# A change to a kernel

A Trainium2 kernel in raw Bass. Each change is traced through the code before it is run; then its result is given, and at the end why.

## The inputs

From the reference program:

~~~python
D_MODEL = 1024
BATCH = 1
SEQ = 1024
DEPTH = 2
GRID_W = 64
CTX_LEN = 256
EPS = 1e-6
F_GROUPS = 4
F_GDIM = 64
F_WIDTH = F_GROUPS * F_GDIM
NA_HEADS = 8
HEAD_DIM = 64
NA_WIDTH = NA_HEADS * HEAD_DIM
NA_WIN_R = 8
NA_WIN_C = 16
ATTN_SCALE = HEAD_DIM ** -0.5
ROPE_BASE = 10000.0
ROPE_HALF = HEAD_DIM // 2
ROPE_PER_AXIS = HEAD_DIM // 4
CONV_WIDTH = 256
CONV_K = 3
N_BRANCH = 3
COL_F = 0
COL_Q = COL_F + F_WIDTH
COL_K = COL_Q + NA_WIDTH
COL_V = COL_K + NA_WIDTH
COL_CX = COL_V + NA_WIDTH
COL_CB = COL_CX + CONV_WIDTH
COL_CC = COL_CB + CONV_WIDTH
COL_G = COL_CC + CONV_WIDTH
IN_WIDTH = COL_G + N_BRANCH * D_MODEL
N_EXPERTS = 16
N_GROUPS = 4
EXPERTS_PER_GROUP = N_EXPERTS // N_GROUPS
TOPK_GROUPS = 1
TOP_K = 2
D_EXPERT = 512
MOE_BLOCK = 128
kernel_name = 'hybrid_fourier_na_conv_grouped_moe_dit'
_drawn_inputs = setup_inputs
def setup_inputs(seed: int = 0) -> dict:
    key = jax.random.key(seed)
    ks = jax.random.split(key, 24)
    D = D_MODEL
    def nrm(k, shape, scale):
        return jax.random.normal(k, shape, jnp.float32) * scale
    return {
        'x': nrm(ks[0], (BATCH, SEQ, D), 1.0),
        'c': nrm(ks[1], (BATCH, D), 1.0),
        'ctx': nrm(ks[2], (BATCH, CTX_LEN, D), 1.0),
        'c_ctx': nrm(ks[3], (D,), 1.0),
        'ada_w': nrm(ks[4], (DEPTH, D, 6 * D), 0.5 * D ** -0.5),
        'ada_b': nrm(ks[5], (DEPTH, 6 * D), 0.02),
        'norm1_g': 1.0 + nrm(ks[6], (DEPTH, D), 0.05),
        'w_in': nrm(ks[7], (DEPTH, D, IN_WIDTH), D ** -0.5),
        'qn_g': 1.0 + nrm(ks[8], (DEPTH, HEAD_DIM), 0.05),
        'kn_g': 1.0 + nrm(ks[9], (DEPTH, HEAD_DIM), 0.05),
        'rpb': nrm(ks[10], (DEPTH, NA_HEADS, 2 * NA_WIN_R - 1, 2 * NA_WIN_C - 1), 0.2),
        'conv_w': nrm(ks[11], (DEPTH, CONV_K, CONV_WIDTH), CONV_K ** -0.5),
        'w_f': nrm(ks[12], (DEPTH, F_WIDTH, D), F_WIDTH ** -0.5),
        'w_na': nrm(ks[13], (DEPTH, NA_WIDTH, D), NA_WIDTH ** -0.5),
        'w_cv': nrm(ks[14], (DEPTH, CONV_WIDTH, D), CONV_WIDTH ** -0.5),
        'w_o': nrm(ks[15], (DEPTH, D, D), D ** -0.5),
        'norm2_g': 1.0 + nrm(ks[16], (DEPTH, D), 0.05),
        'router_w': nrm(ks[17], (D, N_EXPERTS), D ** -0.5),
        'router_b': nrm(ks[18], (N_EXPERTS,), 0.01),
        'w1': nrm(ks[19], (DEPTH, N_EXPERTS, D, D_EXPERT), D ** -0.5),
        'w3': nrm(ks[20], (DEPTH, N_EXPERTS, D, D_EXPERT), D ** -0.5),
        'w2': nrm(ks[21], (DEPTH, N_EXPERTS, D_EXPERT, D), D_EXPERT ** -0.5),
    }
def setup_inputs(seed=0):
    import zlib
    import numpy as np
    out = dict(_drawn_inputs(seed))
    spreads = {}
    factors = {'qn_g': 5.909, 'kn_g': 5.512, 'rpb': 6.499}
    for name, (base, spread) in spreads.items():
        noise = np.random.default_rng([zlib.crc32(name.encode()), seed]).standard_normal(out[name].shape)
        drawn = base * np.exp(spread * noise) if base else spread * noise
        out[name] = __import__('jax').numpy.asarray(drawn.astype(out[name].dtype))
    for name, factor in factors.items():
        out[name] = (out[name] * factor).astype(out[name].dtype)
    return out
~~~

## The kernel

This version passes the check below. Parts that the changes do not touch are left out, as marked.

~~~python
import concourse.bass as bass
from concourse import mybir
from contextlib import ExitStack
import numpy as np
F32 = mybir.dt.float32
F32R = mybir.dt.float32r
I32 = mybir.dt.int32
ALU = mybir.AluOpType
ACT = mybir.ActivationFunctionType
AX = mybir.AxisListType
P = 128
D = 1024
# ... lines 13 to 18 left out
KD = D // P
# ... lines 20 to 40 left out
DE = 512
# ... lines 42 to 58 left out
A_H = A_X + NT * D
A_ATT = A_H + NT * D
# ... lines 61 to 64 left out
A_W13 = A_H
# ... lines 66 to 68 left out
    def __init__(self, sem, base=0):
        self.sem, self.base, self.n = sem, base, 0
# ... lines 71 to 76 left out
def hybrid_backbone(nc, a, out):
    with ExitStack() as es:
# ... lines 79 to 93 left out
        state = dict(
# ... lines 95 to 97 left out
            h2_rows=nc.dram_tensor("h2_rows", [TOK + P, D], F32).ap(),
            acc=nc.dram_tensor("acc", [TOK + P, D], F32).ap(),
            q_rows=nc.dram_tensor("q_rows", [TOK, NAW], F32).ap(),
            k_rows=nc.dram_tensor("k_rows", [TOK, NAW], F32).ap(),
            x_rows=nc.dram_tensor("x_rows", [TOK, D], F32).ap(),
# ... lines 103 to 111 left out
        def sem(name):
            n = names["used"]
            names["used"] += 1
            assert n < STAGE_SEMS
            return stage_semaphores.enter_context(
                nc.semaphore(f"{name}_{names['stage']}", num=sets[names["stage"] % 2][n]))
# ... lines 118 to 130 left out
        def place(at, *dims, dtype=F32):
            skip = at % 8
            start, n = at - skip, int(np.prod(dims)) + skip
            assert start + n <= ARENA
            if (start, n, dtype) not in placed:
                kind = "part" if dtype == F32R else "place"
                placed[start, n, dtype] = nc.alloc_sbuf_tensor_at(f"{kind}_{start}_{n}", [P, n], dtype,
                                                                  offset=arena_base + 4 * start)
            return shaped(placed[start, n, dtype][:, skip:n], dims)
# ... lines 140 to 142 left out
        state["sem"], state["place"], state["clear_last"] = sem, place, clear_last
# ... lines 144 to 156 left out
PLAN_EXPERT = 0
# ... lines 158 to 177 left out
def apart(eng, passed):
    eng.sem_inc(passed, 1)
# ... lines 180 to 184 left out
        sem = s["sem"]
# ... lines 186 to 189 left out
        layer, chunk = divmod(self.chunks[i], self.CH)
# ... lines 191 to 223 left out
        layer, chunk = divmod(self.chunks[i], self.CH)
# ... lines 225 to 233 left out
def norm_row(s, v, w):
    return s["place"]((A_ATT + 3072, w_rows_at()[1][1])[w] + v * D, D)
# ... lines 236 to 241 left out
def arrive_and_project(s, layer, last):
    nc, sem, place, part, vec, mod, banks = (s[k] for k in ("nc", "sem", "place", "part", "vec", "mod", "banks"))
    HI, LO, U = part(A_H, NT, KD, P), part(A_X, NT, KD, P), place(A_U, NT, F_WIDTH)
    X, XN = place(A_H, NT, D), place(A_X, NT, D)
# ... lines 246 to 255 left out
    pick, gain1 = place(at + 1024, 4, P), place(at + 1536, D)
    at += 3072
    gain, shift, g2 = ([norm_row(s, v, w) for w in range(2)] for v in range(3))
    junk = place(at + 2 * D, D)
# ... lines 260 to 304 left out
    if layer == 0:
        weights = [place(a, KD, 512) for a in (raw_at[Q], hi_at[Q], hi_at[V], A_X + 4 * D)]
# ... lines 307 to 317 left out
    with nc.Block() as block:
        @block.sync
        def _(sp):
# ... lines 321 to 343 left out
            else:
                used = sp.value_load(s["plan"][0:1, PLAN_USED:PLAN_USED + 1], min_val=1, max_val=48)
# ... lines 346 to 473 left out
        def _(act):
# ... lines 475 to 483 left out
            def measure(t):
# ... lines 485 to 495 left out
                act.activation(root[:, t:t + 1], sq[:, t:t + 1], ACT.Sqrt, bias=s["eps"][:, 0:1], scale=1.0 / D)\
# ... lines 497 to 710 left out
        def _(pool):
# ... lines 712 to 714 left out
            for m, (c, t) in enumerate(second):
# ... lines 716 to 731 left out
                else:
                    pool.sem_inc(s_res, 1)
# ... lines 734 to 745 left out
    nc, sem, place, vec, banks = s["nc"], s["sem"], s["place"], s["vec"], s["banks"]
# ... lines 747 to 884 left out
    nc, sem, place, banks = s["nc"], s["sem"], s["place"], s["banks"]
# ... lines 886 to 983 left out
    place = s["place"]
# ... lines 985 to 997 left out
    to = attention_inputs(s)[2][(pair * 6 + k) % 3]
# ... lines 999 to 1001 left out
def attention(s, layer, last):
    nc, sem, place, banks, wide, ident = s["nc"], s["sem"], s["place"], s["banks"], s["wide"], s["ident"]
# ... lines 1004 to 1059 left out
    with nc.Block() as block:
        @block.sync
        def _(sp):
# ... lines 1063 to 1083 left out
            sp.sem_inc(s_q, 16 * NQD)
            sp.sem_inc(s_k, 16)
            sp.sem_inc(s_bias[0], 32)
# ... lines 1087 to 1109 left out
        def _(pe):
            def turn(pair, half):
# ... lines 1112 to 1116 left out
                for bank, src, of in ((0, qs, q_tiles), (2, ks, k_tiles)):
# ... lines 1118 to 1121 left out
                    else:
                        pe.sem_inc(s_kt, 1)
# ... lines 1124 to 1270 left out
        def _(act):
            def copy_queries(pair, half, turns):
# ... lines 1273 to 1275 left out
                elif last:
                    act.sem_inc(s_qc, 1)
# ... lines 1278 to 1318 left out
def gates_and_merge(s, layer, last):
    nc, sem, place, banks, part = s["nc"], s["sem"], s["place"], s["banks"], s["part"]
# ... lines 1321 to 1330 left out
    if last:
        tail = NTX * D
# ... lines 1333 to 1347 left out
    zeros = place(ARENA - D, D)
    ada = layer == 0
    pieces = [place(A_R + 6 * TOK + b * D, 2, 512) for b in range(2)]
    sums = place(at + 2048, 2, 512)
    ones = place(at + 2048 + D, 8)
# ... lines 1353 to 1375 left out
    with nc.Block() as block:
        @block.sync
        def _(sp):
            s["clear_last"](sp)
            sp.sem_inc(s_w[0], 16)
            sp.sem_inc(s_w[2], 16)
# ... lines 1382 to 1389 left out
            else:
                sp.dma_start(s["acc"].rearrange("(p a) d -> p a d", p=P),
                             zeros.unsqueeze(1).broadcast_to([P, TOK // P + 1, D])).then_inc(s_fill, 16)
# ... lines 1393 to 1398 left out
        def _(pe):
            pe.sem_inc(s_bm, U)
# ... lines 1401 to 1471 left out
        def _(dve):
# ... lines 1473 to 1516 left out
            dve.sem_inc(s_pr, 3)
            if ada:
                dve.sem_inc(s_ac, 1)
# ... lines 1520 to 1525 left out
                                      ALU.subtract).then_inc(s_slo, 1)
            chunks(dve, body)
            if ada:
                dve.wait_ge(s_keep, GATE_CHUNKS)
        @block.gpsimd
        def _(pool):
            def clear():
                if ada:
                    pool.wait_ge(s_sum, GATE_CHUNKS)
                pool.memset(zeros, 0.0).then_inc(s_zero, 1)
            def body(i, b, final, modulate):
                for n, (q, span) in enumerate(work):
                    if q == 0:
                        continue
                    t0, tn = spans[span]
                    c = b * 2 * NS + n - NS
                    pool.wait_ge(s_pr, i * U + (b * U + n + 4))
                    pool.wait_ge(s_mg, i * (2 * NS) + (c + 2))
                    to = MERGED[:, bass.ds(i + b, 1), t0:t0 + tn].rearrange("p o n -> p (o n)")
                    apart(pool, s_pool)
                    pool.tensor_tensor(to, to, prod[c % 2][:, 0:tn], ALU.add).then_inc(s_mg, 1)
            pool.sem_inc(s_mg, 2)
            chunks(pool, body, clear)
            pool.wait_ge(s_mg, 2 + KD * NS * 2)
def broadcast_columns(s, pe, columns, bank):
    for j, col in enumerate(columns):
        mm = pe.matmul(bank[:, j * P:(j + 1) * P], col.broadcast_to([P, P]), s["ident"][:], start=True, stop=True)
    return mm
def mix_and_route(s, layer, last):
    nc, sem, place, vec, mod, banks, part = (s[k] for k in ("nc", "sem", "place", "vec", "mod", "banks", "part"))
    NQ = NTX if last else NT
    NW = 1 if last else 2
    MERGED, MLO, MHI = merged_rows(s, last), part(A_R, KD, SEQ if last else TOK), part(A_H, NT, KD, P)
    at = A_R + KD * TOK
    wo = [place(A_ATT, KD, 512), place(at, KD, 512)]
    wlo = [part(A_ATT, KD, 512), part(at, KD, 512)]
    whi = [part(A_ATT + 4096, KD, 512), part(at + 4096, KD, 512)]
    g1 = place(A_ATT + 8192, 2, D)
    X, H2 = [place(i * D, D) for i in range(3)], [place((3 + i) * D, D) for i in range(3)]
    mul, add = place(6 * D, 2, D), place(8 * D, 2, D)
    HT2 = [place(A_H + t * D, KD, P) for t in range(NQ)]
    junk = [place(A_H + t * D, D) for t in range(NQ)]
    at = A_R + KD * TOK + 8192
    tmp, n2 = [place(at + i * 512, 512) for i in range(2)], place(5 * D, D)
    at += D
    rw = place(at, KD, EXP)
    rt = place(at + KD * EXP, RT_TOTAL)
    ones = place(at + KD * EXP + RT_TOTAL, P)
    at += KD * EXP + RT_TOTAL + P
    tri, thr, iota = rt[:, RT_TRI:RT_TRI + P], rt[:, RT_THR:RT_THR + NT], rt[:, RT_IOTA:RT_IOTA + EXP]
    desc, start = rt[:, RT_DESC:RT_DESC + EXP], rt[:, RT_START:RT_START + EXP]
    upto, row = rt[:, RT_UPTO:RT_UPTO + EXP], rt[:, RT_ROW:RT_ROW + 1]
    free = [at]
    def cell(*dims):
        at, size = free[0], int(np.prod(dims))
        free[0] += (size + 7) // 8 * 8
        return place(at, *dims)
    S, M, OH = ([cell(*dims) for _ in range(2)] for dims in ((2, EXP), (2, EXP), (2, 2 * EXP)))
    MS = [cell(EXP) for _ in range(2)]
    SB, T1, T2 = cell(2, EXP), cell(2, EXP), cell(2, 2 * EXP)
    hi, both, top, mark = cell(8, 2), cell(8, 2), cell(8), cell(8)
    one, wd, fd = cell(2), cell(2, 2), cell(2, 2)
    sq, root, rstd = cell(NT), cell(NT), cell(NT)
    sc2 = cell(KD, 2)
    nb, acc, nbr, cmp, cols, before = cell(8), cell(EXP), cell(EXP), cell(EXP), cell(8), cell(EXP)
    info, infof = s["info"], s["info"][:].bitcast(F32)
    dest, plan = s["dest"], s["plan"]
    s_w = [sem(f"w_o_loaded_{i}") for i in range(2)]
    s_xl, s_xst, s_hst = ([sem(f"{name}_{i}") for i in range(3)] for name in ("x_loaded", "x_stored", "h2_stored"))
    s_ld, s_init = sem("constants_loaded"), sem("slots_emptied")
    s_whi, s_wlo, s_mhi, s_mlo = sem("weights_hi"), sem("weights_lo"), sem("merged_hi"), sem("merged_lo")
    s_b, s_bc, s_sh, s_mul, s_one = sem("mod_rows"), sem("mod_rows_copied"), sem("scale2"), sem("scale2_gain"), \
        sem("ones")
    s_mm, s_t, s_x = sem("out_product"), sem("gated_out"), sem("x_updated")
    s_sq, s_rt, s_r, s_a, s_h2 = sem("squares2"), sem("root2"), sem("rstd2"), sem("rows_scaled2"), sem("h2_ready")
    s_tn, s_tc, s_lg, s_sg = sem("h2_turned"), sem("h2_turned_copied"), sem("logits"), sem("router_scores")
    s_c, s_m, s_wt = sem("routing_step"), sem("chosen"), sem("weights_known")
    s_ms = sem("chosen_before")
    s_pp, s_rk, s_dest = sem("ranks"), sem("ranks_read"), sem("slots_known")
    s_cnt, s_nb, s_up, s_cols, s_row = sem("counts"), sem("blocks"), sem("blocks_upto"), sem("plan_columns"), \
# ... lines 1606 to 1612 stand in the diff
        return 2 * h + t if t < 2 else 2 * t + h
    def updated(t):
        return order(t, 1) + 1
    with nc.Block() as block:
        @block.sync
        def _(sp):
            s["clear_last"](sp)
            def load_x(t):
                rows = s["x_rows"][t * P:(t + 1) * P]
                if layer == 0:
                    rows = s["a"]["x"][0][t * P:(t + 1) * P] if t < NTX else \
                        s["a"]["ctx"][0][(t - NTX) * P:(t - NTX + 1) * P]
                sp.dma_start(X[t % 3], rows).then_inc(s_xl[t % 3], 16)
            load_x(0)
            for i in range(2):
                rows = slice(4 * i, 4 * i + 4)
                sp.dma_start(wo[1][:, rows], s["a"]["w_o"][layer, 1, :, rows]).then_inc(s_w[i], 16)
            load_x(1)
            sp.dma_start(n2, s["a"]["norm2_rows"][layer]).then_inc(s_ld, 16)
            load_x(2)
            sp.dma_start(rw, s["a"]["router_w"]).then_inc(s_ld, 16)
            sp.dma_start(rt, s["a"]["routing"]).then_inc(s_ld, 16)
            sp.dma_start(info[:].rearrange("p t j c -> p (t j c)"), s["a"]["info_rows"]).then_inc(s_ld, 16)
            sp.dma_start(s["slot_info"], s["a"]["info_empty"]).then_inc(s_init, 16)
            for t in range(NQ):
                if t == NQ - 1:
# ... lines 1639 to 1644 stand in the diff
                sp.wait_ge(s_x, updated(t))
                to = s["out"][0] if last else s["x_rows"]
                sp.dma_start(to[t * P:(t + 1) * P], X[t % 3]).then_inc(s_xst[t % 3], 16)
                sp.wait_ge(s_h2, t + 1)
                sp.dma_start(s["h2_rows"][t * P:(t + 1) * P], H2[t % 3]).then_inc(s_hst[t % 3], 16)
                if t + 3 < NQ:
                    sp.wait_ge(s_xst[t % 3], 16 * (t // 3 + 1))
                    load_x(t + 3)
                if t == 6:
                    sp.wait_ge(s_lg, 4)
# ... lines 1655 to 1660 stand in the diff
        @block.tensor
        def _(pe):
            def broadcast(n):
                v, w, h = broadcasts[n]
                if v == 1:
                    pe.wait_ge(s_sh, 1)
                if n >= 4:
                    pe.wait_ge(s_bc, n - 3)
                src = (mod[:, layer, 2 * KD:3 * KD, :], sc2, mod[:, layer, CB:CB + KD, :])[v]
                broadcast_columns(s, pe, [src[:, 4 * h + j, w:w + 1] for j in range(4)], banks[4 + n % 4])\
                    .then_inc(s_b, 1)
            def product(t, h):
                n = order(t, h)
                if n >= 4:
                    pe.wait_ge(s_t, n - 3)
                if h == 0:
                    pe.wait_ge(s_mlo, t + 1)
                for k in range(KD):
                    if t == 0:
                        pe.wait_ge(s_wlo, h * KD + k + 1)
                    mm = split_product(pe, banks[n % 4][:], (MHI[:, t, k, :], MLO[:, k, t * P:(t + 1) * P]),
                                       (whi[h][:, k, :], wlo[h][:, k, :]), k == 0, k == KD - 1)
                mm.then_inc(s_mm, 1)
            def turn(t):
                pe.wait_ge(s_h2, t + 1)
                if t == 0:
                    pe.wait_ge(s_bc, len(broadcasts))
                else:
                    pe.wait_ge(s_tc, 2 * t)
                for h in range(2):
                    for j in range(4):
                        mm = pe.transpose(banks[4 + h][:, j * P:(j + 1) * P],
                                          H2[t % 3][:, (4 * h + j) * P:(4 * h + j + 1) * P], s["ident"][:])
                    mm.then_inc(s_tn, 1)
            def logits(t):
                if t == 0:
                    pe.wait_ge(s_ld, 64)
                elif t % 2 == 0:
                    pe.wait_ge(s_sg, t // 2)
                pe.wait_ge(s_tc, 2 * t + 2)
                at = t % 2 * EXP
                for k in range(KD):
                    mm = pe.matmul(banks[6][:, at:at + EXP], HT2[t][:, k, :], rw[:, k, :], start=k == 0,
                                   stop=k == KD - 1)
                mm.then_inc(s_lg, 1)
            def rank(p):
                if p == 0:
                    pe.wait_ge(s_one, 1)
                    pe.wait_ge(s_zero, 1)
                else:
                    pe.wait_ge(s_rk, p)
                    pe.wait_ge(s_ms, p)
                pe.wait_ge(s_m, p + 1)
                pe.matmul(banks[7][:, 0:2 * EXP], tri, M[p % 2].rearrange("p t e -> p (t e)"), start=True, stop=False)
                pe.matmul(banks[7][:, EXP:2 * EXP], ones, M[p % 2][:, 0], start=False, stop=False)
                pe.matmul(banks[7][:, 0:2 * EXP].rearrange("p (t e) -> p t e", e=EXP), ones,
                          MS[(p + 1) % 2].unsqueeze(1).broadcast_to([P, 2, EXP]), start=False, stop=True)\
                    .then_inc(s_pp, 1)
            for n in range(2 * NW):
                broadcast(n)
            product(0, 0)
            product(1, 0)
            for n in range(2 * NW, 6 * NW):
                broadcast(n)
            product(0, 1)
            product(1, 1)
            turn(0)
            for i in range(2, NQ + 3):
                if i < NQ:
                    product(i, 0)
                if i - 2 < NQ:
                    logits(i - 2)
                if i % 2 == 0 and i >= 4:
                    rank(i // 2 - 2)
                if i < NQ:
                    product(i, 1)
                if i - 1 < NQ:
                    turn(i - 1)
            pe.wait_ge(s_sg, NQ // 2)
            pe.wait_ge(s_ms, NQ // 2)
# ... lines 1741 to 1749 left out
        def _(act):
# ... lines 1751 to 1767 left out
            def norm(t):
# ... lines 1769 to 1771 left out
                act.activation(root[:, t:t + 1], sq[:, t:t + 1], ACT.Sqrt, bias=s["eps"][:, 0:1], scale=1.0 / D)\
# ... lines 1773 to 1943 left out
        @block.gpsimd
        def _(pool):
            def leave_merged(t):
                pool.wait_ge(s_mhi, t + 1)
                at = slice(t * P, (t + 1) * P)
                pool.tensor_tensor(MLO[:, :, at], MERGED[:, :, at], MHI[:, t].bitcast(F32), ALU.subtract)\
                    .then_inc(s_mlo, 1)
            def send(t):
                pool.wait_ge(s_dest, t // 2 + 1)
                for j in range(2):
                    pool.indirect_dma_start(
                        out=s["slot_info"], out_offset=bass.IndirectOffsetOnAxis(dest[:, j, t:t + 1], 0),
                        in_=info[:, t, j], in_offset=None).then_inc(s_sent, 16)
            for t in range(3):
                leave_merged(t)
            pool.wait_ge(s_init, 16)
            for i in range(2, NQ + 3):
                if i + 1 < NQ:
                    leave_merged(i + 1)
                if i % 2 == 0 and i >= 4:
                    send(i - 4)
                    send(i - 3)
            pool.wait_ge(s_sent, 32 * NQ)
def experts(s, layer, last):
    nc, sem, place, banks, part, vec = (s[k] for k in ("nc", "sem", "place", "banks", "part", "vec"))
    MAXB = ((SEQ if last else TOK) * 2 + EXP * (P - 1)) // P
    ROUNDS = MAXB // 2
    w13 = place(A_W13, 2, 2 * KD, DE)
    wlo, whi = part(A_W13, 2, 2 * KD, DE), part(A_W13 + 16384, 2, 2 * KD, DE)
    w2 = place(A_W13 + 32768, 2, DE // P, D)
    at = 0
    xb = [place(at + i * D, D) for i in range(2)]
    at += 2 * D
    xhi, xlo = [part(at + i * D, KD, P) for i in range(2)], [part(at + (2 + i) * D, KD, P) for i in range(2)]
    xraw = [place(at + (2 + i) * D, KD, P) for i in range(2)]
    at += 4 * D
    yb = [place(at + i * D, D) for i in range(2)]
    at += 2 * D
    sl, h3, gt = place(at, DE), place(at + DE, DE), place(at + 3 * DE, 4, P)
    gl = h3
    g2 = [place(at + 2 * DE, DE), place(A_W13 + 40960, DE)]
    plan = s["plan"]
    ident = s["ident"]
    PIECES = 4
    PK = 2 * KD // PIECES
    s_w13 = [[sem(f"w13_loaded_{b}_{i}") for i in range(PIECES)] for b in range(2)]
    s_w2 = [sem("w2_loaded_even"), sem("w2_loaded_odd")]
    s_whi, s_split = sem("w13_hi"), sem("w13_split")
    s_xb = [s["pool_dma_sem"](f"slots_loaded_{q}") for q in range(2)]
    s_add = s["y_added"] = s["pool_dma_sem"]("y_added")
    s_ahead, s_free = [sem(f"next_{name}_loaded") for name in ("x", "f", "v")], sem("even_slot_passed")
    s_tail, s_sc, s_b, s_bc = sem("blocks_passed"), sem("scale1_done"), sem("norm_rows"), sem("norm_rows_copied")
    next_rows = [(v, h) for v in (2, 0, 1) for h in range(2)]
    s_nhi, s_nlo, s_room = sem("next_hi"), sem("next_lo"), sem("even_w2_passed")
    s_ig, s_is = ([sem(f"{name}_{q}") for q in range(2)] for name in ("tokens_to_load", "tokens_to_add"))
    togather, toadd = s["togather"], s["toadd"]
    weight = [t[:].bitcast(F32)[:, 1:2] for t in toadd]
    s_tx, s_xh, s_xl, s_h1, s_h3, s_sl, s_g = sem("slots_turned"), sem("slots_hi"), sem("slots_lo"), \
        sem("w1_product"), sem("w3_product"), sem("silu"), sem("gated")
    s_tg, s_gc, s_3c, s_done = sem("gated_turned"), sem("gated_copied"), sem("w3_product_copied"), sem("stores_done")
    s_y, s_yc, s_sp = sem("w2_product"), sem("y_copied"), sem("loads_passed")
    s_pass, s_yz = sem("gathers_passed"), sem("y_zeroed")
    if last:
        s_g2, s_g2c, s_yg = sem("g2_rows"), sem("g2_rows_copied"), sem("y_times_g2")
    def slot_of(e):
        return (e + last) % 2
    def loaded_ahead(e, i):
        return e == 0 or last and e == 1 and i < PIECES // 2
    def rounds(eng, body):
        used = eng.value_load(plan[0:1, PLAN_USED:PLAN_USED + 1], min_val=1, max_val=MAXB)
        with eng.Fori(0, ROUNDS) as r:
            with eng.If(used > r * 2 + 1):
                body(r)
        return used
    def block_start(eng, n):
        return eng.value_load(plan[0:1, bass.ds(n + PLAN_START, 1)], min_val=0, max_val=EXP * CAP // P) * P
    with nc.Block() as block:
        @block.sync
        def _(sp):
            s["clear_last"](sp)
# ... lines 2024 to 2030 stand in the diff
                    before = sp.value_load(plan[0:1, PLAN_BEFORE + e:PLAN_BEFORE + e + 1], min_val=0, max_val=MAXB + 2)
                if e == 1:
                    for q in range(2):
                        sp.wait_ge(s_xb[q], 16)
                for i in range(PIECES):
                    if loaded_ahead(e, i):
                        sp.sem_inc(s_w13[b][i], 16)
                        continue
                    if e >= 2:
                        sp.wait_ge(s_split, e * PIECES + i + 1)
                        if i % (PIECES // 2) == 0:
                            sp.wait_ge((s_h1, s_h3)[2 * i // PIECES], before + 1)
                            apart(sp, s_sp)
# ... lines 2044 to 2050 stand in the diff
                    apart(sp, s_sp)
                if e >= 1:
                    load_w2(e)
            if not last:
                done = sp.value_load(plan[0:1, PLAN_BEFORE + EXP:PLAN_BEFORE + EXP + 1], min_val=0, max_val=MAXB + 2)
            if not last:
                for s_product in (s_h1, s_h3):
                    sp.wait_ge(s_product, done + 1)
                    apart(sp, s_free)
                sp.dma_start(place(A_H, NT, D)[:, 0:NTX], s["x_rows"][0:SEQ].rearrange("(t p) d -> p t d", p=P))\
                    .then_inc(s_ahead[0], 16)
                for i, (c, n) in enumerate(((0, F_WIDTH), (3, NAW))):
                    sp.dma_start(place(w_rows_at()[0][c], KD, n),
                                 s["a"]["w_rows"][layer + 1, :, KS[c] * KD:KS[c] * KD + n * KD]
                                 .rearrange("p (k n) -> p k n", k=KD)).then_inc(s_ahead[1 + i], 16)
                sp.wait_ge(s_y, done * 2 + 2)
                sp.sem_inc(s_room, 1)
                sp.wait_ge(s_ahead[0], 16)
            for b in range(2):
                for i in range(PIECES):
                    sp.wait_ge(s_w13[b][i], 16 * (EXP // 2))
                sp.wait_ge(s_w2[b], 16 * (EXP // 2 + 1))
        @block.tensor
        def _(pe):
            pe.sem_inc(s_h1, 1)
            pe.sem_inc(s_h3, 1)
            pe.sem_inc(s_y, 2)
            def turn_slots(half, b, n):
                if half == 0:
                    pe.wait_ge(s_xb[b], n // 2 * 16 + 16)
                pe.wait_ge(s_xh, n * 4 + (2 * half + 2))
                for j in range(4):
                    mm = pe.transpose(banks[half][:, j * P:(j + 1) * P],
                                      xb[b][:, (4 * half + j) * P:(4 * half + j + 1) * P], ident[:])
                mm.then_inc(s_tx, 1)
            def up(a, b, e, slot):
                for k in range(KD):
                    if k % PK == 0:
                        pe.wait_ge(s_split, e * PIECES + ((a * KD + k) // PK + 2 * PIECES + 1))
                    mm = split_product(pe, banks[2 + a][:], (xhi[b][:, k, :], xlo[b][:, k, :]),
                                       [w[:, bass.ds(slot, 1), a * KD + k, :].rearrange("p o n -> p (o n)")
                                        for w in (whi, wlo)], k == 0, k == KD - 1)
                mm.then_inc((s_h1, s_h3)[a], 1)
            if last:
                for h in range(2):
                    cols = [s["mod"][:, layer, 5 * KD + 4 * h + j, 0:1] for j in range(4)]
                    broadcast_columns(s, pe, cols, banks[6 + h]).then_inc(s_g2, 1)
                pe.wait_ge(s_g2c, 2)
            for n in range(2):
                turn_slots(0, n, n)
                turn_slots(1, n, n)
            first = pe.value_load(plan[0:1, PLAN_EXPERT:PLAN_EXPERT + 1], min_val=0, max_val=EXP - 1)
            slot = pe.snap(slot_of(first), min_val=0, max_val=1)
            pe.wait_ge(s_xl, 2)
            pe.wait_ge(s_sl, 1)
            up(0, 0, first, slot)
            pe.wait_ge(s_3c, 1)
            up(1, 0, first, slot)
            def turn_gated(r, b):
                pe.wait_ge(s_g, r * 2 + (b + 2))
                pe.wait_ge(s_gc, r * 2 + (b + 1))
# ... lines 2112 to 2118 stand in the diff
                pe.wait_ge(s_gc, r * 2 + (b + 2))
                for h in range(2):
                    pe.wait_ge(s_yc, r * 4 + (2 * b + h + 1))
                    for k in range(4):
                        mm = pe.matmul(banks[6 + h][:], gt[:, k, :],
                                       w2[:, bass.ds(slot, 1), k, h * 512:(h + 1) * 512]
                                       .rearrange("p o n -> p (o n)"), start=k == 0, stop=k == 3)
                    mm.then_inc(s_y, 1)
            def body(r):
                experts_of = [pe.value_load(plan[0:1, bass.ds(r * 2 + (b + PLAN_EXPERT), 1)], min_val=0, max_val=EXP - 1)
                              for b in range(3)]
                slots = [pe.snap(slot_of(e), min_val=0, max_val=1) for e in experts_of]
                for b in range(2):
                    pe.wait_ge(s_xl, r * 4 + (2 * b + 4))
                    pe.wait_ge(s_sl, r * 2 + (b + 2))
                    up(0, 1 - b, experts_of[b + 1], slots[b + 1])
                    turn_slots(0, b, r * 2 + (b + 2))
                    turn_gated(r, b)
# ... lines 2137 to 2149 stand in the diff
            pe.sem_inc(s_h1, 2)
            pe.sem_inc(s_h3, 2)
            pe.sem_inc(s_y, 4)
            if not last:
                pe.wait_ge(s_yc, R * 4 + 4)
                apart(pe, s_tail)
                pe.wait_ge(s_sc, 2)
                for n, (v, h) in enumerate(next_rows):
                    if n >= 2:
                        pe.wait_ge(s_bc, n - 1)
                    broadcast_columns(s, pe, norm_columns(s, layer + 1, v, 0, h), banks[6 + n % 2]).then_inc(s_b, 1)
        @block.scalar
        def _(act):
            def load_tokens(to, n, loaded):
                act.dma_start(to[:], s["slot_info"][bass.ds(block_start(act, n), P)]).then_inc(loaded, 16)
            for b in range(2):
                load_tokens(togather[b], b, s_ig[b])
            for b in range(2):
                act.dma_start(toadd[b][:], s["slot_info"][EXP * CAP:EXP * CAP + P]).then_inc(s_is[b], 16)
            act.sem_inc(s_sl, 1)
            act.sem_inc(s_gc, 1)
            act.sem_inc(s_3c, 1)
            act.sem_inc(s_yc, 2)
            act.sem_inc(s_xh, 4)
            act.sem_inc(s_tg, 1)
            if last:
                for h in range(2):
                    act.wait_ge(s_g2, h + 1)
                    act.activation(g2[h], banks[6 + h][:], ACT.Copy).then_inc(s_g2c, 1)
            def copy_turned(half, b, n):
                act.wait_ge(s_tx, n * 2 + (half + 1))
                for to in (xraw[b], xhi[b]):
                    act.activation(to[:, 4 * half:4 * half + 4].rearrange("p a b -> p (a b)"), banks[half][:], ACT.Copy)\
                        .then_inc(s_xh, 1)
            def silu(n):
                act.wait_ge(s_h1, n + 2)
                act.wait_ge(s_g, n + 1)
                act.activation(sl, banks[2][:], ACT.Silu).then_inc(s_sl, 1)
            def copy_h3(n):
                act.wait_ge(s_h3, n + 2)
                act.wait_ge(s_g, n + 1)
                act.wait_ge(s_tg, n + 1)
                act.activation(h3, banks[3][:], ACT.Copy).then_inc(s_3c, 1)
            for n in range(2):
                copy_turned(0, n, n)
                copy_turned(1, n, n)
                load_tokens(togather[n], n + 2, s_ig[n])
            silu(0)
            copy_h3(0)
            def load_to_add(r, b):
                act.wait_ge(s_add, r * 32 + (16 * b + 16))
                apart(act, s_done)
                load_tokens(toadd[b], r * 2 + b, s_is[b])
            def copy_gated(r, b):
                act.wait_ge(s_tg, r * 2 + (b + 2))
                act.activation(gt.rearrange("p a b -> p (a b)"), banks[4][:], ACT.Copy).then_inc(s_gc, 1)
            def copy_y(r, b):
                act.wait_ge(s_is[b], r * 16 + 32)
                for h in range(2):
                    act.wait_ge(s_y, r * 4 + (2 * b + h + 3))
                    act.activation(yb[b][:, h * 512:(h + 1) * 512], banks[6 + h][:], ACT.Copy, scale=weight[b])\
                        .then_inc(s_yc, 1)
            def body(r):
                for b in range(2):
                    act.wait_ge(s_xb[b], r * 16 + 32)
                    apart(act, s_done)
                    load_tokens(togather[b], r * 2 + (b + 4), s_ig[b])
                    load_to_add(r, b)
                    silu(r * 2 + (b + 1))
                    copy_turned(0, b, r * 2 + (b + 2))
                    copy_gated(r, b)
                    copy_h3(r * 2 + (b + 1))
                    copy_turned(1, b, r * 2 + (b + 2))
                    copy_y(r, b)
            used = rounds(act, body)
            R = act.snap(used // 2)
            if not last:
                copy_gated(R, 0)
            load_to_add(R, 0)
            copy_y(R, 0)
# ... lines 2230 to 2234 left out
            for b in range(2):
                act.wait_ge(s_ig[b], R * 16 + 32)
                act.wait_ge(s_xb[b], R * 16 + 32)
            apart(act, s_done)
        @block.vector
        def _(dve):
            dve.sem_inc(s_split, 2 * PIECES)
            with dve.Fori(0, EXP - 1, 2) as e:
                for n in range(2):
                    b = slot_of(n)
# ... lines 2245 to 2252 left out
            if last:
                used = dve.value_load(plan[0:1, PLAN_USED:PLAN_USED + 1], min_val=1, max_val=MAXB)
# ... lines 2255 to 2276 left out
        def _(pool):
            pool.sem_inc(s_g, 1)
# ... lines 2279 to 2337 left out
            add_block(pool.snap(used // 2), 0)
def finish_adds(s, layer, last):
    nc = s["nc"]
    s_go = s["sem"]("adds_passed")
    with nc.Block() as block:
        @block.sync
        def _(sp):
            s["clear_last"](sp)
            used = sp.value_load(s["plan"][0:1, PLAN_USED:PLAN_USED + 1], min_val=1, max_val=48)
# ... lines 2347 to 2404 left out
def kernel(**inputs):
# ... lines 2406 to 2414 left out
    for layer in range(DEPTH):
# ... lines 2416 to 2439 left out
    w13 = np.stack([arr(n).reshape(DEPTH, EXP, KD, P, DE).transpose(0, 1, 3, 2, 4) for n in ("w1", "w3")], 3)
    data = dict(
# ... lines 2442 to 2449 left out
        w13=w13.reshape(DEPTH, EXP, P, 2 * KD, DE), w2=arr("w2").reshape(DEPTH, EXP, DE // P, P, D).transpose(0, 1, 3, 2, 4),
# ... lines 2451 to 2457 left out
    out = nc.dram_tensor("out_x", (1, TOK + P, D), F32, kind="ExternalOutput").ap()
    hybrid_backbone(nc, aps, out)
    return run(nc, [feeds], core_ids=[0]).results[0]["out_x"][:, 0:SEQ]
~~~

## The check

Each version is built for the chip and then run in the instruction-level simulator with its race detector on. The run must end, and the outputs must be finite and agree with the reference within bounds. A version can fail by a data race, a semaphore race, a deadlock, NaN or inf, wrong values, a read of memory that it has not written, or a refusal by the build. The simulator fills memory that was never written with NaN and refuses most reads of bytes that still belong to an earlier tile.

## Change 1, to the kernel above

~~~diff
--- before.py
+++ after.py
@@ -1606,7 +1606,8 @@
         sem("plan_rows")
     s_sent, s_zero, s_w1 = s["pool_dma_sem"]("tokens_sent"), sem("no_tokens_before"), sem("w1_loaded")
     w13 = place(A_W13, 2, 2 * KD, DE)
-    s_w0 = sem("w13_loaded")
+    w2 = place(A_W13 + 32768, DE // P, D)
+    s_w0, s_w2 = sem("w13_loaded"), sem("w2_loaded")
     broadcasts = [(v, w, h) for v in range(3) for w in range(NW) for h in range(2)]
     CM, CB = 4 * KD, 3 * KD
     def order(t, h):
@@ -1639,6 +1640,7 @@
                     if last:
                         sp.wait_ge(s_mm, 2 * NQ)
                         sp.dma_start(w13[:, 1], s["a"]["w13"][layer, 0]).then_inc(s_w0, 16)
+                        sp.dma_start(w2, s["a"]["w2"][layer, 0]).then_inc(s_w2, 16)
                     else:
                         sp.wait_ge(s_lg, 8)
                         sp.dma_start(w13[:, 0, KD:], s["a"]["w13"][layer, 0, :, KD:]).then_inc(s_w0, 16)
@@ -1655,6 +1657,9 @@
                     sp.dma_start(w13[:, 0, 0:KD], s["a"]["w13"][layer, int(last), :, 0:KD]).then_inc(s_w1, 16)
             sp.wait_ge(s_w1, 16)
             sp.wait_ge(s_w0, 16)
+            if not last:
+                sp.dma_start(w2, s["a"]["w2"][layer, 0]).then_inc(s_w2, 16)
+            sp.wait_ge(s_w2, 16)
             for q in range(3):
                 sp.wait_ge(s_xst[q], 16 * len(range(q, NQ, 3)))
                 sp.wait_ge(s_hst[q], 16 * len(range(q, NQ, 3)))
@@ -2024,7 +2029,7 @@
             for b in range(2):
                 sp.sem_inc(s_w2[b], 16)
             def load_w2(e):
-                sp.dma_start(w2[:, slot_of(e)], s["a"]["w2"][layer, e]).then_inc(s_w2[e % 2], 16)
+                sp.dma_start(w2[:, e % 2], s["a"]["w2"][layer, e]).then_inc(s_w2[e % 2], 16)
             for e in range(EXP):
                 b = slot_of(e)
                 if e >= 2:
@@ -2044,7 +2049,7 @@
                     sp.dma_start(w13[:, b, i * PK:(i + 1) * PK], s["a"]["w13"][layer, e, :, i * PK:(i + 1) * PK])\
                         .then_inc(s_w13[b][i], 16)
                 if e == 1:
-                    load_w2(0)
+                    sp.sem_inc(s_w2[0], 16)
                 if e >= 2:
                     sp.wait_ge(s_w2[e % 2], 16 * (e // 2 + 1))
                     sp.wait_ge(s_y, before * 2 + 2)
@@ -2112,7 +2117,8 @@
                 for j in range(4):
                     mm = pe.transpose(banks[4][:, j * P:(j + 1) * P], gl[:, j * P:(j + 1) * P], ident[:])
                 mm.then_inc(s_tg, 1)
-            def down(r, b, e, slot):
+            def down(r, b, e):
+                slot = pe.snap(e % 2, min_val=0, max_val=1)
                 evens, odds = pe.snap(e // 2 * 16 + 32), pe.snap((e + 1) // 2 * 16 + 16)
                 pe.wait_ge(s_w2[0], evens)
                 pe.wait_ge(s_w2[1], odds)
@@ -2137,13 +2143,12 @@
                     pe.wait_ge(s_3c, r * 2 + (b + 2))
                     up(1, 1 - b, experts_of[b + 1], slots[b + 1])
                     turn_slots(1, b, r * 2 + (b + 2))
-                    down(r, b, experts_of[b], slots[b])
+                    down(r, b, experts_of[b])
             used = rounds(pe, body)
             R = pe.snap(used // 2)
             e = pe.value_load(plan[0:1, bass.ds(R * 2 + PLAN_EXPERT, 1)], min_val=0, max_val=EXP - 1)
-            slot = pe.snap(slot_of(e), min_val=0, max_val=1)
             turn_gated(R, 0)
-            down(R, 0, e, slot)
+            down(R, 0, e)
             pe.wait_ge(s_h1, R * 2 + 2)
             pe.wait_ge(s_h3, R * 2 + 2)
             pe.wait_ge(s_y, R * 4 + 4)
~~~

### Trace

1. The diff in order.
 - Mix setup: new view `w2 = place(A_W13 + 32768, DE // P, D)` and one more semaphore, `s_w2`.
 - Mix SP, last layer: after `sp.wait_ge(s_mm, 2 * NQ)`, a DMA of expert 0's w2.
 - Mix SP tail: the same DMA when `not last`, then `sp.wait_ge(s_w2, 16)` in both layers.
 - `load_w2`: target slot `slot_of(e)` becomes `e % 2`.
 - `e == 1`: `load_w2(0)` becomes `sp.sem_inc(s_w2[0], 16)`.
 - `down`: takes no slot and snaps `e % 2`; both callers are changed and one old snap goes.

2. Addresses. `A_ATT = A_H + NT * D` is A_H + 10240 (NT = 10). In experts, w2 is [2, 4, 1024] from A_H + 32768: slot 0 covers +32768 to +36864, slot 1 runs to +40960. The new view has 4096 words and equals slot 0 exactly. The source is `[layer, 0]` of a (DEPTH, EXP, P, 4, D) array, so [P, 4, D] on both sides, both F32.

3. What does mix hold there? A_R is in left-out lines. `g1` ends at A_ATT + 8192 + 2048, which is A_H + 20480. If A_R lies exactly there, MLO fills A_H + 20480 to at most 30720, `wo[1]`/`wlo[1]` fill 30720 to 34816, and `whi[1]` reaches 38912. The new w2 would then cover weight storage of the second column half. From A_R + 18432 on come `tmp`, `rw`, `rt`, `ones` and the cells, at or above A_H + 38912, clear of the view's end at 36864. A smaller A_R would put MLO over live `g1`. A larger one moves the tail further away and leaves only MLO or second-half weights under the view. X, H2, `mul` and `add` fill words 0 to 10240; HT2 and `junk` sit in the first 10240 words of A_H.

4. Are those weights finished before the last layer's DMA? Their final reader is `product(t, 1)`. `mm.then_inc(s_mm, 1)` sits on the last matmul of each of the 2 * NQ = 16 products, and the DMA follows `wait_ge(s_mm, 16)`. The Trainium skill's TensorEngine page says matmuls start and complete in program order, so 16 covers every product. The splits that read `wo[1]` and write `whi[1]`/`wlo[1]` precede the products through `s_wlo`; MLO and MERGED work precedes them through `s_mlo`. Closed.

5. Layer 0 has no such wait beside the new DMA. Its SP queue has gone through `sp.wait_ge(s_x, updated(t))` for every t. For t = 9, `order(9, 1)` is 2 * 9 + 1 = 19, so the wait is for 20, the number of half-row updates. The first trips agree: order(0,0)=0, (1,0)=1, (0,1)=2, (1,1)=3, (2,0)=4. An updated half row needs its product, so 20 updates imply 20 products read out. The updating engine's lines are left out; the names `gated_out` and `x_updated` and the PE's reuse wait `s_t >= n - 3` fit this chain. The DMA is therefore behind the weights' last reads.

6. Is the load landed before experts reads it? Mix SP waits `s_w2 >= 16`, with one DMA per layer raising it by 16, inside the block. A full 16 means that all data has landed, as the skill's DMA page states. Experts then begins a new block. Its `xb` to `g2[0]` tiles end by word 10240, `wlo`/`whi` end at A_W13 + 32768, and `g2[1]` starts at +40960. Nothing printed writes slot 0 before `load_w2(2)`.

7. Slot mapping in experts. The last layer's `slot_of(0)` is 1, whereas the preload is in slot 0. Does any w2 access retain the old mapping? `load_w2` writes `e % 2` and `down` reads `e % 2`; these are the only printed w2 accesses. Expert 0 reads slot 0, expert 1 slot 1, expert 15 slot 1. `up` keeps `slot_of` for w13, whose preload at `w13[:, 1]` in the last layer matches. The mapping agrees on both sides.

8. Semaphore counts. Each `s_w2[b]` is seeded with 16. At e = 1, `s_w2[0]` becomes 32 by `sem_inc`, and expert 1's DMA takes `s_w2[1]` to 32. `down` for e = 0 waits evens 32, odds 0 + 16. For e = 1: evens 32, odds 32. For e = 2: evens 48, odds 32. For e = 15: evens 7 * 16 + 32 = 144, odds 144. The final SP wait is 16 * 9 = 144; evens reach 16 + 16 + 7 * 16 = 144. All are met.

9. Can the immediate increment let a wait pass early? SP waits `s_w2[0] >= 32` at e = 2 before issuing the next even DMA, and both increments so far come from SP in order. A wait for 48 needs the full DMA of expert 2. Expert 0's bytes landed in the preceding block, so 32 carries no unfinished transfer.

10. Overwriting. `load_w2(2)` reuses expert 0's slot after `s_y >= before * 2 + 2`; e and e - 2 share a slot under both mappings, so the guard protects the same pair. Expert 1's load goes into slot 1, which in mix held at most `whi[1]` or tail data, dead across the block boundary. `s_room` in the non-last layer protects the even slot, where `slot_of(e)` equals `e % 2`, so it is unchanged.

11. Build questions. `pe.snap(e % 2, min_val=0, max_val=1)` has the form of the old snap with `last` false. Inside the body it adds one short-lived value per `down`. Mix's listed plain semaphores rise from 49 to 50 against `assert n < STAGE_SEMS`, whose value is left out; experts draws about 46. This cannot be closed from printed lines. The place cache gets a new key and name, and the range ends below experts' own w2.

12. Deadlock. The last layer's added DMA follows an existing wait and adds none before the store loop. The tail wait depends only on its own DMA. No cycle arises.

13. Forecast: a pass. The riskiest access is the layer 0 preload over second-half weights, closed by `sp.wait_ge(s_x, updated(t))` at 20; in the last layer `sp.wait_ge(s_mm, 2 * NQ)` closes it. The remaining doubts are the semaphore budget and the unprinted A_R.

Verdict before the run: it passes the check (chance of passing: 88 in 100).

### Result

The version read memory that it had not written, or went out of bounds.

~~~text
RuntimeError: Attempt to read data for sbuf tensor place_43008_8192_10620 (id: 185) accessed memory that's potentially conflicting with
  - place_43008_4096_99 (line 137, 
~~~

## Trying a fix

The message, cut after `line 137,`, names a read through `place_43008_8192_10620` that meets `place_43008_4096_99`. In `place`, names hold start and words. The 8192 words are the `w2` of `experts`, 2 * 4 * 1024; the 4096 words are the view that change 1 adds to `mix_and_route`, 4 * 1024. Both start at `A_W13 + 32768`. `placed` is keyed by `(start, n, dtype)`, so they are two tensors. The preload writes the small one, `sp.sem_inc(s_w2[0], 16)` replaces the load through the large one, and `down` reads bytes that still belong to the small tensor. Equal addresses and a landed DMA do not cure that. The preload must write through the 8192-word tensor, as the `w13` preload already shares its key; copying in `experts` would lose the preload.

~~~diff
--- before.py
+++ after.py
@@ -1607,5 +1607,5 @@
     s_sent, s_zero, s_w1 = s["pool_dma_sem"]("tokens_sent"), sem("no_tokens_before"), sem("w1_loaded")
     w13 = place(A_W13, 2, 2 * KD, DE)
-    w2 = place(A_W13 + 32768, DE // P, D)
+    w2 = place(A_W13 + 32768, 2, DE // P, D)[:, 0]
     s_w0, s_w2 = sem("w13_loaded"), sem("w2_loaded")
     broadcasts = [(v, w, h) for v in range(3) for w in range(NW) for h in range(2)]
~~~

Both functions now get the same cached tensor, and both preload DMAs write its slot 0, which `down` reads as `e % 2`. Addresses, bytes, waits and counts stay as before. The wider tensor also spans words that `mix_and_route` likely still uses, but slot 1 is not written there; `w13` already coexists with `HT2` in that way. The remaining risk is a fault later in the run, such as the last layer's slot mapping, whose printed accesses agree. Chance of passing: 88 in 100.

The patched version passed the check.

The two runs differ only in the tensor that the preload writes through, so the pass confirms that the second tensor caused the refusal, and that the changed slots and counts hold in the simulator; the patched version was not run on a chip. The patch quiets the ownership check: addresses, bytes, waits and order are the same as before. It adds no wait and gives up nothing of the change, neither the preload nor the `e % 2` mapping.

## Why change 1 failed

The deciding rule is the one that the check states: most reads of bytes that still belong to an earlier tile are refused, here the read in `down`, and the tile is the allocation, not the address. Before the change, `load_w2(0)` wrote expert 0's weights inside `experts`, through the tensor that `down` reads.

By the printed code, a chip would read the right weights in the failing version too: both tensors use `offset=arena_base + 4 * start`, slot 0 has the same layout, and `sp.wait_ge(s_w2, 16)` waits for the load.

The trace in hindsight. Step 11 held the fault and passed over it: "The place cache gets a new key and name, and the range ends below experts' own w2." It called the key new, though `arrive_and_project` in layer 0 already places 4096 F32 words at that start (`hi_at[V]`), and did not ask whether `down` reads through it. Its second half is also wrong: the new range, +32768 to +36864, is slot 0 of experts' w2, as step 2 says. Step 2 had the 4096 words beside the two-slot view, and `if (start, n, dtype) not in placed` shows that the two are different tensors.

Step 6 asked only whether the data had landed and whether anything overwrote it, not through which tensor it was written. Step 7 compared slot numbers only. The existing w13 preload was the pattern to compare with: `mix_and_route` and `experts` both call `place(A_W13, 2, 2 * KD, DE)`, so they share one key. The patched version does the same for w2.

The semaphore counts in steps 8 and 11 (144; 49 to 50) recount correctly. Step 13's named doubts, the semaphore budget and A_R, were not the cause.

To carry over. When a load moves to an earlier stage and its consumer keeps its own view, compare the allocation key of writer and reader (start, total size, dtype), since in this kernel an equal start with another size or dtype is a different tensor to the checker.
